# A change to a kernel

A Trainium2 kernel in raw Bass. Each change is traced through the code before it is run; then its result is given, and at the end why.

## The inputs

From the reference program:

~~~python
D_MODEL = 1024
BATCH = 1
SEQ = 1024
DEPTH = 1
DEC_BATCH = 1
DEC_SEQ = 512
PAST_LEN = 128
HEAD_DIM = 64
NA_HEADS = 8
WG_HEADS = 8
WG_KV_HEADS = 2
WG_GROUP = WG_HEADS // WG_KV_HEADS
NA_WIDTH = NA_HEADS * HEAD_DIM
WG_WIDTH = WG_HEADS * HEAD_DIM
WG_KV_WIDTH = WG_KV_HEADS * HEAD_DIM
MIX_WIDTH = NA_WIDTH + WG_WIDTH
IN_WIDTH = 3 * NA_WIDTH + WG_WIDTH + 2 * WG_KV_WIDTH
D_FF = -(-8 * D_MODEL // (3 * 256)) * 256
GRID_W = 64
NA_WIN_ROWS = 8
NA_WIN_COLS = 16
N_META = 16
WINDOW = 128
BLOCK = 128
T5_BUCKETS = 32
T5_MAX_DIST = 128
EPS = 1e-6
NEG_INF = -1e30
SPLITS = (NA_WIDTH, 2 * NA_WIDTH, 3 * NA_WIDTH, 3 * NA_WIDTH + WG_WIDTH,
          3 * NA_WIDTH + WG_WIDTH + WG_KV_WIDTH)
kernel_name = "hybrid_na_swa_encoder"
_drawn_inputs = setup_inputs
def setup_inputs(seed: int = 0) -> dict:
    key = jax.random.key(seed)
    ks = jax.random.split(key, 20)
    f32 = jnp.float32
    def nrm(k, shape, scale):
        return jax.random.normal(k, shape, f32) * scale
    def gain(k, shape):
        return 1.0 + 0.02 * jax.random.normal(k, shape, f32)
    return {
        "x_prompt": nrm(ks[0], (BATCH, SEQ, D_MODEL), 1.0),
        "x_sample": nrm(ks[1], (DEC_BATCH, DEC_SEQ, D_MODEL), 1.0),
        "meta_tokens": nrm(ks[2], (N_META, D_MODEL), 1.0),
        "t5_table": nrm(ks[3], (T5_BUCKETS, WG_HEADS), 0.1),
        "norm1_g": gain(ks[4], (DEPTH, D_MODEL)),
        "w_in": nrm(ks[5], (DEPTH, D_MODEL, IN_WIDTH), D_MODEL ** -0.5),
        "qn_a_g": gain(ks[6], (DEPTH, HEAD_DIM)),
        "kn_a_g": gain(ks[7], (DEPTH, HEAD_DIM)),
        "rpb_a": nrm(ks[8], (DEPTH, NA_HEADS, 2 * NA_WIN_ROWS - 1, 2 * NA_WIN_COLS - 1), 0.1),
        "qn_b_g": gain(ks[9], (DEPTH, HEAD_DIM)),
        "kn_b_g": gain(ks[10], (DEPTH, HEAD_DIM)),
        "sink_b": nrm(ks[11], (DEPTH, WG_HEADS), 0.5),
        "outn_a_g": gain(ks[12], (DEPTH, NA_WIDTH)),
        "outn_b_g": gain(ks[13], (DEPTH, WG_WIDTH)),
        "w_out": nrm(ks[14], (DEPTH, MIX_WIDTH, D_MODEL), MIX_WIDTH ** -0.5),
        "norm2_g": gain(ks[15], (DEPTH, D_MODEL)),
        "w_gate": nrm(ks[16], (DEPTH, D_MODEL, D_FF), D_MODEL ** -0.5),
        "w_up": nrm(ks[17], (DEPTH, D_MODEL, D_FF), D_MODEL ** -0.5),
        "w_down": nrm(ks[18], (DEPTH, D_FF, D_MODEL), D_FF ** -0.5),
    }
def setup_inputs(seed=0):
    import zlib
    import numpy as np
    out = dict(_drawn_inputs(seed))
    spreads = {}
    factors = {'qn_a_g': 4.822,
     'kn_a_g': 5.285,
     'qn_b_g': 4.968,
     'kn_b_g': 4.933,
     'sink_b': 8.0,
     'outn_a_g': 15.765,
     'outn_b_g': 15.586,
     'norm2_g': 5.117,
     't5_table': 3.443,
     'rpb_a': 3.094}
    for name, (base, spread) in spreads.items():
        noise = np.random.default_rng([zlib.crc32(name.encode()), seed]).standard_normal(out[name].shape)
        drawn = base * np.exp(spread * noise) if base else spread * noise
        out[name] = __import__('jax').numpy.asarray(drawn.astype(out[name].dtype))
    for name, factor in factors.items():
        out[name] = (out[name] * factor).astype(out[name].dtype)
    return out
~~~

## The kernel

This version passes the check below. Parts that the changes do not touch are left out, as marked.

~~~python
from contextlib import ExitStack
import numpy as np
import concourse.bass as bass
from concourse import mybir
F32 = mybir.dt.float32
F32R = mybir.dt.float32r
ALU = mybir.AluOpType
ACT = mybir.ActivationFunctionType
P = 128
D = 1024
KT = D // P
SEG = 512
# ... lines 13 to 15 left out
META = 16
# ... lines 17 to 21 left out
WIN = 384
MK = META + 2
# ... lines 24 to 28 left out
SEGS = {"prompt": (0, 1), "sample": (2,)}
PAD_A = 32
LEN_A = 800
LEN_BM = 144
# ... lines 33 to 38 left out
GROUP = 4
# ... lines 40 to 46 left out
def hybrid_encoder_layer(nc, x_prompt, x_sample, meta_tokens, t5_table, norm1_g, w_in, qn_a_g, kn_a_g,
# ... lines 48 to 53 left out
    def at(name, shape, dtype, offset):
        size = 4
        for s in shape[1:]:
            size *= s
        assert offset % 32 == 0 and BASE + offset + size <= END, (name, offset, size)
        return nc.alloc_sbuf_tensor_at(name, list(shape), dtype, offset=BASE + offset)
# ... lines 60 to 72 left out
    eps = r("eps", [P, 1])
    gains = r("gains", [P, 4])
    sink = r("sink", [P, NA])
    block = r("block", [P, NA])
    out_gain = r("out_gain", [P, KT])
    ones = r("ones", [P, 2])
# ... lines 79 to 84 stand in the diff
    spare = at("spare", [P, SLOTS, 2 * SEG], F32, r.offset)
    kall = r("kall", [P, SLOTS, 2 * SEG], F32R)
    kmeta = r("kmeta", [P, SLOTS, MK], F32R)
    v_at = r.offset
# ... lines 89 to 110 left out
    raw = [s(f"raw{i}", [P, SEG + META]) for i in range(2)]
# ... lines 112 to 115 left out
    sq_of, rt_of = [], []
# ... lines 117 to 122 left out
    qs = {"prompt": [[s2(f"qs_p{i}{j}", [P, 2 * SEG], F32R)[:, :] for j in "hl"] for i in range(2)]}
    s2 = Region(v_at + 4 * 1280 * 4)
    qs["sample"] = [[s2(f"qs_s{i}{j}", [P, SEG], F32R)[:, :] for j in "hl"] for i in range(2)]
    qs["sample"] += [[kall[:, 8 + 2 * i + j, SEG:2 * SEG] for j in range(2)] for i in range(2)]
    bias = [s(f"bias{i}", [P, 2 * KEYS + MK + 2 * P]) for i in range(2)]
    early_at = s.offset
# ... lines 129 to 134 stand in the diff
    bd_ = s("bd", [P, 2, 2, GROUP, HD], F32R)
    bd = [bd_[:, i] for i in range(2)]
    bd += [kall[:, 6 + i, SEG:2 * SEG].rearrange("p (j t d) -> p j t d", j=2, d=HD) for i in range(2)]
    negm = s("negm", [P, 2, 8])
    lsum = s("lsum", [P, 2, 8])
# ... lines 140 to 145 stand in the diff
    woh, wol = s("woh", [P, KT, D], F32R), s("wol", [P, KT, D], F32R)
    msh = [s(f"msh{i}", [P, KT, P], F32R) for i in range(2)]
    msl = [s(f"msl{i}", [P, KT, P], F32R) for i in range(2)]
    assert v_at + 3 * 10240 <= s.offset and s.offset + 2 * D * 4 <= v_at + 4 * 10240
    wo_early = [at(f"wo_early{k}", [P, D], F32, (early_at if k < 2 else s.offset) + k % 2 * D * 4)
# ... lines 151 to 188 left out
    with ExitStack() as ctx:
        bank = [ctx.enter_context(nc.psum_tensor(f"bank{i}", [P, 512], F32)) for i in range(8)]
        def sem(name):
            return ctx.enter_context(nc.semaphore(name))
# ... lines 193 to 218 left out
        w_lo = sem("w_lo")
        mm_done = sem("mm_done")
# ... lines 221 to 223 left out
        root_done = sem("root_done")
        recip_done = sem("recip_done")
        normed = sem("normed")
        k_hi = sem("k_hi")
        k_lo = sem("k_lo")
        v_turned = sem("v_turned")
        v_hi = sem("v_hi")
        v_lo = sem("v_lo")
# ... lines 232 to 237 stand in the diff
        q_hi_pool = sem("q_hi_pool")
        q_lo = sem("q_lo")
        q_twin = sem("q_twin")
        q_dup = [sem(f"q_dup{hh}") for hh in range(2)]
        scored = sem("scored")
# ... lines 243 to 315 left out
        def phase_end(eng, k):
            eng.drain().then_inc(phase_done, 1)
            eng.wait_ge(phase_done, 5 * k)
        def product(pe, out, lhs, rhs, start, stop):
            pe.matmul(out, lhs[0], rhs[0], start=start, stop=False, skip_group_check=True)
            pe.matmul(out, lhs[0], rhs[1], start=False, stop=False, skip_group_check=True)
            return pe.matmul(out, lhs[1], rhs[0], start=False, stop=stop, skip_group_check=True)
# ... lines 323 to 329 stand in the diff
            first = 0 if g == 0 else 5 + 4 * (g - 1)
            src = x_of["sample"] if g == 2 else x_of["prompt"]
            t0 = 0 if g == 2 else g * SEG
            tiles = [(first + i, P, i * P, src[t0 + i * P:t0 + (i + 1) * P, :]) for i in range(4)]
            if g == 0:
                tiles.append((first + 4, META, SEG, meta_tokens[:, :]))
            return tiles
        def pairs(eng, body):
# ... lines 338 to 343 left out
            body(8, "kvb", 0)
        def columns(kind, slot, i):
            if kind == "q":
                return i * P + (0 if slot == 0 else 1536)
# ... lines 348 to 353 stand in the diff
            return 5 * g + (i if kind == "kv" else 4)
        def units(g, kind, slot):
            if g == 0 and kind != "q":
                return [(0, SEG // 2, bank[slot], bank[4 + slot]),
                        (SEG // 2, SEG // 2 + META, bank[2 + slot], bank[5])]
            return [(0, SEG, bank[slot], bank[4 + slot])]
# ... lines 360 to 364 left out
        def v_dests(g, kind, i):
            c = 8 if kind == "kvb" else i * 2
            out = []
            if kind == "kvb":
                t0 = 0 if g == 2 else 4 * g
                parts = [(bank[6], 0, P, t0)]
            elif g == 2:
                parts = [(bank[6], 0, P, 0)]
            else:
                parts = [(bank[6 + j], 64 * g, 64, 4 * j) for j in range(2)]
            for b, p0, rows, t0 in parts:
                src = b[0:rows, :].rearrange("p (t f) -> p t f", f=P)
                dst = vhl[p0:p0 + rows, t0:t0 + 4, bass.ds(c, 2), :]
                src = src.rearrange("p t (h d) -> p t h d", d=HD)
# ... lines 379 to 385 stand in the diff
            out = []
            for u0, w, k, c0 in spans:
                for e in range(2):
                    own = slice(64 * e, 64 * e + 64)
                    src = rt[own, u0:u0 + w].rearrange("p (o c) -> p o c", o=1)
                    for half in ((e,) if kind == "kv" else (e, 1 - e)):
                        slot = bass.ds(i * 2 + e, 1) if kind == "kv" else bass.ds(NA + 2 * e + half, 1)
                        if half == e:
                            native = k[own, slot, c0:c0 + w]
                        out.append((src, k[64 * half:64 * half + 64, slot, c0:c0 + w],
                                    k[64 - 64 * half:P - 64 * half, slot, c0:c0 + w], native))
# ... lines 397 to 402 stand in the diff
        def where(n):
            h = n // 8 if n < 128 else 16 + (n - 128) // 4
            return h, n - first_tile(h)
        class Head:
# ... lines 407 to 427 left out
            def q_parts(self):
                out = []
                for j, g in enumerate(SEGS[self.seq]):
                    src = qm[self.own, g, self.chunk, :]
                    if self.group == "B":
                        dst = [q[self.own, j * SEG:(j + 1) * SEG] for q in self.qs]
                    else:
                        src = src.rearrange("p (r t c) -> p t r c", t=self.nt, c=self.cols)
                        dst = [q[self.own, :].rearrange("p (t r c) -> p t r c", t=self.nt,
                                                        c=self.cols)[:, :, 8 * j:8 * j + 8, :]
                               for q in self.qs]
                    out.append((src, *dst))
                return out
# ... lines 441 to 497 left out
        def q_raised(h):
            if 2 <= h < 16:
                return q_hi_pool, h - 1
            return q_hi, h + 1 if h < 2 else h - 13
# ... lines 502 to 550 left out
        def _(sp):
            def norm_first(g, tiles=(0, 1, 2), gain_at=0):
                for k in tiles:
                    m, rows, _, src = norm_tiles(g)[k]
# ... lines 555 to 574 left out
            def lay_out_b(i):
                p0, n, k0, n0, off = (16 * i, 16, MK, WIN, LEN_BM + P - 1) if i < 8 else (0, P, 0, MK, P - 1)
# ... lines 577 to 580 left out
            def weight_loads(g):
                if g == 0:
                    sp.wait_ge(line_out, 16 * 7)
                for it in range(1, 9):
# ... lines 585 to 587 left out
                    for slot in range(2):
                        sp.wait_ge(w_lo, 18 * g + it * 2 + slot - 1)
# ... lines 590 to 642 left out
            def bias_load(h):
                H = Head(h)
                head = H.p * 2 + H.hh
                if H.group == "A":
                    if h % 16 == 0:
                        sp.wait_ge(table_a_out[h // 16], 16 * H.cols)
                    else:
                        wait(sp, bias_ready, max(H.rows_free, h // 16 * 16))
# ... lines 651 to 659 left out
            def double_q(h):
                H = Head(h)
                sp.wait_ge(*q_raised(h))
                sp.dma_start(f32(H.qs[0][H.other, :]), f32(H.qs[0][H.own, :])).then_inc(q_dup[H.hh], 16)
            def store_sums(pair):
                nt = Head(2 * pair).nt
                sp.wait_ge(rt_out, pair + 1)
# ... lines 667 to 672 stand in the diff
                    row = rt_dram[pair, hh * H.nt:hh * H.nt + H.nt, :].rearrange("(o t) q -> o (t q)", o=1)
                    sp.dma_start(H.rinv_q()[64 * hh:64 * hh + 64, :], row.broadcast_to((64, H.nt * P))
                                 ).then_inc(rt_spread[pair % 2], 16)
            def lay_out_a1(c):
                R, W = GEO["sample"]
# ... lines 678 to 681 left out
            def attention_first(seq):
                first = HEADS_OF[seq][0]
                sp.wait_ge(w_lo, 36 if seq == "prompt" else 54)
                sp.dma_start(mask_a[:, :, :], c_mask_a[first // 16]).then_inc(att_const, 16)
                bias_load(first)
            def attention_loads(seq):
                first, end = HEADS_OF[seq]
                ahead = Head(first).ahead
# ... lines 690 to 692 left out
                for h in range(first, end):
# ... lines 694 to 705 left out
                    if h in (25, 27):
                        sp.wait_ge(bias_ready, 24)
                        wo_load(0 if h == 25 else 1)
                if seq == "prompt":
                    sp.wait_ge(scored, first_tile(end - 1))
                    norm_first(2, (0, 1), 2)
                store_sums(end // 2 - 1)
                if seq == "prompt":
                    sp.wait_ge(scored, first_tile(end))
                    norm_first(2, (2,), 2)
                spread_sums(end // 2 - 1)
            sp.wait_ge(w_lo, 18)
            first_weights(1)
            norm_rest(1)
# ... lines 720 to 726 stand in the diff
            norm_rest(2)
# ... lines 728 to 734 stand in the diff
            def ffn_load(raw, cols, s_in, c):
                sp.dma_start(raw[:, :, :], cols[:, :, bass.ds(c * 2 * P, 2 * P)]).then_inc(s_in, 16)
            def ffn_down(pair):
                for j in range(2):
                    sp.dma_start(draw[j][:, :], w_down[0, bass.ds((pair * 2 + j) * P, P), :]).then_inc(down_in, 16)
# ... lines 740 to 769 left out
            sp.wait_ge(o_done, TILES["sample"][1] // GROUP)
# ... lines 771 to 775 left out
            x_tiles = [x_of[q].rearrange("(t p) d -> p t d", p=P) for q in ("prompt", "sample")]
# ... lines 777 to 794 left out
        def _(pool):
            pool.memset(line_a[:, :], 0.0).then_inc(line_zero, 1)
            def project(g):
                def weight_lo(it):
                    for slot in range(2):
                        pool.wait_ge(w_hi, 18 * g + it * 2 + slot + 1)
                        pool.tensor_tensor(wl[slot][:, :, :], wraw[slot][:, :, :], f32(wh[slot][:, :, :]),
                                           ALU.subtract).then_inc(w_lo, 1)
                def body(it, kind, i):
                    if kind != "kvb":
                        weight_lo(it + 1)
# ... lines 806 to 813 stand in the diff
                for src, hi, _ in H.q_parts():
                    op = pool.tensor_copy(hi, src)
                op.then_inc(q_hi_pool, 1)
            def lower_q(h):
                H = Head(h)
                pool.wait_ge(*q_raised(h))
                for src, hi, lo in H.q_parts():
                    op = pool.tensor_tensor(lo, src, f32(hi), ALU.subtract)
                op.then_inc(q_lo, 1)
                pool.wait_ge(q_lo, h + 1)
            def masks(h):
# ... lines 825 to 828 left out
                if H.group == "B":
# ... lines 830 to 834 left out
                    op.then_inc(bias_ready, 1)
# ... lines 836 to 842 left out
                op.then_inc(bias_ready, 1)
            def meta_values(h):
                H = Head(h)
                wait(pool, o_done, H.bd_free // GROUP)
                for j, src in enumerate((vmh, vml)):
                    v = f32(src[:, H.v_col:H.v_col + HD]).rearrange("p (o d) -> p o d", o=1)
                    own = block[:, GROUP * j:GROUP * j + GROUP].rearrange("p (t o) -> p t o", o=1)
# ... lines 850 to 852 left out
            def scale_pair(pair):
                pool.wait_ge(rt_spread[pair % 2], 32 * (pair // 2 + 1))
                pool.wait_ge(o_out, first_tile(2 * pair + 2) // GROUP)
# ... lines 856 to 858 left out
            def mix_lo(i, slot):
                waits_apart(pool, (ms_hi, i * 2 + slot + 1))
                pool.tensor_tensor(msl[slot][:, :, :], mix_tile(i, slot), f32(msh[slot][:, :, :]),
                                   ALU.subtract).then_inc(ms_lo, 1)
# ... lines 863 to 866 left out
                pool.tensor_copy(pmeta[:, g % 2, :].rearrange("p (t m) -> p t m", m=META),
                                 logit[:, first:first + GROUP, 0:META]).then_inc(meta_kept, 1)
# ... lines 869 to 880 stand in the diff
                    if h > first and seq == "prompt":
                        keep_meta(H.first // GROUP - 1)
                    raised = first < h < end - ahead and q_raised(h + ahead)[0] is q_hi_pool
                    if raised:
                        pool.wait_ge(meta_kept, H.first // GROUP)
                        raise_q(h + ahead)
                        pool.wait_ge(*q_raised(h + ahead))
# ... lines 888 to 891 left out
                    if first < h < end - ahead:
                        pool.wait_ge(bias_ready, h + ahead + 1)
# ... lines 894 to 920 left out
            def down_low(c):
                for j in range(2):
                    pool.wait_ge(down_hi, c * 2 + j + 1)
                    pool.tensor_tensor(dl[j][:, :], draw[j][:, :], f32(dh[j][:, :]), ALU.subtract).then_inc(down_lo, 1)
# ... lines 925 to 939 left out
        def _(act):
# ... lines 941 to 948 left out
            def norm(g):
# ... lines 950 to 964 left out
                phase_end(act, END_OF[f"norm{g}"])
            def weight_hi(g, it, slot, free):
                act.wait_ge(w_in_sem[slot], 16 * (9 * g + it + 1))
# ... lines 968 to 976 stand in the diff
                    normed_slots = (0, 1) if kind == "q" else (0,)
                    j0 = normed_number(g, kind, 0, i)
                    if isinstance(it, int) and it == 0:
                        wait(act, v_turned, 5 * g)
                        wait(act, k_lo, 5 * g)
                    for slot in range(2):
# ... lines 983 to 985 left out
                        else:
                            act.wait_ge(mm_done, 18 * g + it * 2 + slot + 1)
                        wait(act, normed, j0 - 1 if kind == "q" and slot == 0 and not isinstance(i, int) else j0)
                        if slot in normed_slots:
                            for u0, w, b, _ in us:
# ... lines 991 to 996 stand in the diff
                            for j, (_, _, b, _) in enumerate(us):
                                src, dst = b[:, 0:n], raw[1][:, j * n:(j + 1) * n]
# ... lines 999 to 1009 left out
                    for slot in normed_slots:
                        act.wait_ge(mean_done, j0 + slot + 1)
                        if kind != "q":
                            wait(act, k_lo, v_number(g, kind, i))
# ... lines 1014 to 1019 stand in the diff
                            op = act.activation(hi, src, ACT.Copy)
                        if g == 0:
# ... lines 1022 to 1041 stand in the diff
                act.wait_ge(maxed, n + 1)
                act.activation(x, x, ACT.Exp, bias=negm[:, h % 2, t:t + 1], scale=-1.0,
                               accum_out=lsum[:, h % 2, t:t + 1]).then_inc(expd, 1)
            def raise_p(n):
# ... lines 1046 to 1049 left out
                act.activation(turned_to(pth, n), bank[2 + n % 2][:, 0:k * P].rearrange("p (k c) -> p k c", c=P),
                               ACT.Copy).then_inc(p_hi, 1)
            def raise_meta(g):
# ... lines 1053 to 1055 left out
                act.activation(pmhl[0:64, g % 2, :], bank[3][0:64, WIN:WIN + P], ACT.Copy).then_inc(m_hi, 1)
            def copy_out(g):
                h, t = where(g * GROUP)
                act.wait_ge(o_done, g + 1)
                for src, dst in Head(h).o_parts(t // GROUP, 1):
                    op = act.activation(dst, src, ACT.Copy)
                op.then_inc(o_half, 1)
            def attention(seq):
# ... lines 1064 to 1071 stand in the diff
                    pair = pair_beside(n - 1, seq)
                    if pair is not None:
                        rows = 2 * Head(2 * pair).nt
                        act.wait_ge(rt_turned, pair + 1)
                        act.wait_ge(p_turned, min(n, n1))
                        wait(act, rt_stored, 16 * pair)
                        act.activation(rt_sb[0:rows, :], bank[2][0:rows, WIN:WIN + P], ACT.Copy
                                       ).then_inc(rt_out, 1)
                    if n % GROUP == 2 and n0 <= n - 6 < n1:
                        raise_meta((n - 6) // GROUP)
                    if n0 <= n - 1 < n1:
# ... lines 1083 to 1088 stand in the diff
                            stage_q(h + ahead, True)
            act.wait_ge(eps_ready, 1)
# ... lines 1091 to 1098 left out
            def mix_split(i, slot, first=False):
                if not first:
                    act.wait_ge(mix_mm, (i - 1) * 4 + slot * 2 + 2)
                act.activation(msh[slot][:, :, :], mix_tile(i, slot), ACT.Copy).then_inc(ms_hi, 1)
# ... lines 1103 to 1133 left out
            for k in range(KT):
# ... lines 1135 to 1137 left out
                act.activation(woh[:, k, :], wo_raw(k), ACT.Copy, scale=out_gain[:, k:k + 1]).then_inc(wo_hi, 1)
# ... lines 1139 to 1160 left out
            def standing_high(n, raw, i):
# ... lines 1162 to 1164 left out
                act.activation(sth[:, i, :, :], standing(raw, i), ACT.Copy).then_inc(st_hi, 1)
            def moving_high(g, i):
# ... lines 1167 to 1169 left out
                act.activation(mvh[:, i, :, :], moving(g, i), ACT.Copy).then_inc(mv_hi, 1)
            def block21(n, raw, s_in, c):
                act.wait_ge(s_in, (c + 1) * 16)
                wait(act, st_lo_dve, n * 2)
                act.activation(A21_OR_S2, quarters(raw)[1, 0], ACT.Copy).then_inc(a21_out, 1)
            def down_high(c):
                act.wait_ge(down_in, (c + 1) * 32)
                wait(act, down_mm, c * 8)
                for j in range(2):
                    act.activation(dh[j][:, :], draw[j][:, :], ACT.Copy).then_inc(down_hi, 1)
            def first_product(n):
                act.wait_ge(prod, n * 7 + 1)
                wait(act, comb, n * 5 - 4)
                act.activation(e1[:, :], X, ACT.Copy).then_inc(e_done, 1)
# ... lines 1184 to 1186 left out
            def act_high(c):
                wait(act, down_mm, c * 8)
                for j in range(2):
                    act.wait_ge(m_done, c * 4 + 3 + j)
                    act.activation(acth[:, j, :], act_f[:, j, :], ACT.Copy).then_inc(act_hi, 1)
# ... lines 1192 to 1243 left out
        def _(dve):
            dve.memset(eps[:, :], EPS).then_inc(eps_ready, 1)
# ... lines 1246 to 1256 left out
            def norm_scale(g, m, rows):
                dve.wait_ge(g_in, 16 * (g + 1))
                dve.wait_ge(rms_done, m + 1)
                dve.reciprocal(rms[0:rows, m:m + 1], rms[0:rows, m:m + 1]).then_inc(rinv_done, 1)
                dve.wait_ge(rinv_done, m + 1)
                x = xt[g][m % 3][0:rows, :]
                dve.scalar_tensor_tensor(out=x, in0=x, scalar=rms[0:rows, m:m + 1], in1=g1[g][0:rows, :],
                                         op0=ALU.mult, op1=ALU.mult).then_inc(xn_done, 1)
            def norm(g):
                tiles = norm_tiles(g)
                def evac(m, rows, c0):
                    for b in range(2):
# ... lines 1269 to 1273 left out
                        dve.tensor_tensor(htl[sl], src, f32(hth[sl]), ALU.subtract).then_inc(turned_lo, 1)
# ... lines 1275 to 1278 left out
                        evac(*tiles[k - 1][:3])
                evac(*tiles[-1][:3])
# ... lines 1281 to 1289 stand in the diff
                    for slot in (0, 1) if kind == "q" else (0,):
                        j = normed_number(g, kind, slot, i)
                        us = units(g, kind, slot)
                        dve.wait_ge(root_done, j + 1)
                        for u0, w, _, _ in us:
                            op = dve.reciprocal(rt[slot][:, u0:u0 + w], rt[slot][:, u0:u0 + w])
                        op.then_inc(recip_done, 1)
                        dve.wait_ge(recip_done, j + 1)
# ... lines 1298 to 1306 left out
                        op.then_inc(normed, 1)
                    if kind != "q":
                        dve.wait_ge(v_hi, v_number(g, kind, i) + 1)
                        for src, hi, lo in v_dests(g, kind, i):
                            op = dve.tensor_tensor(lo, src, f32(hi), ALU.subtract)
                        if g == 0:
                            c = 4 * P if kind == "kvb" else i * P
                            op = dve.tensor_tensor(vml[:, bass.ds(c, P)], bank[5][:, 0:P],
                                                   f32(vmh[:, bass.ds(c, P)]), ALU.subtract)
                        op.then_inc(v_lo, 1)
                        dve.wait_ge(k_hi, v_number(g, kind, i) + 1)
                        for x, _, lo, native in k_parts(g, kind, i):
# ... lines 1319 to 1326 stand in the diff
                w = H.width(t)
                if t == 0:
                    dve.wait_ge(bias_ready, h + 1)
# ... lines 1330 to 1332 left out
                dve.wait_ge(scored, n + 1)
                dve.tensor_tensor_reduce(logit[:, n % (2 * GROUP), 0:w], bank[n % 2][:, 0:w], H.bias_of(t),
                                         -1.0, 3e38, ALU.add, ALU.min, negm[:, h % 2, t:t + 1]).then_inc(maxed, 1)
            def lower_p(n):
# ... lines 1337 to 1339 left out
                dve.tensor_tensor(turned_to(ptl, n), bank[2 + n % 2][:, 0:k * P].rearrange("p (k c) -> p k c", c=P),
                                  f32(turned_to(pth, n)), ALU.subtract).then_inc(p_lo, 1)
# ... lines 1342 to 1347 left out
            def lower_meta(g):
# ... lines 1349 to 1351 left out
                dve.tensor_tensor(pm[64:P, :], bank[3][0:64, WIN:WIN + P], f32(pm[0:64, :]), ALU.subtract
                                  ).then_inc(m_lo, 1)
# ... lines 1354 to 1376 stand in the diff
                        lower_p(n - 2)
                        h, t = where(n - 2)
                        if t == Head(h).nt - 1:
# ... lines 1380 to 1382 left out
                            dve.reciprocal(rinv[:, c:c + t + 1], lsum[:, h % 2, 0:t + 1]).then_inc(inv_done, 1)
# ... lines 1384 to 1398 left out
            for k in range(KT):
                dve.wait_ge(wo_hi, k + 1)
                dve.scalar_tensor_tensor(out=wol[:, k, :], in0=wo_raw(k), scalar=out_gain[:, k:k + 1],
                                         in1=f32(woh[:, k, :]), op0=ALU.mult, op1=ALU.subtract).then_inc(wo_lo, 1)
            def normed2(i, slot, first):
# ... lines 1404 to 1406 left out
                dve.reciprocal(r_, r_).then_inc(y_inv, 1)
# ... lines 1408 to 1410 left out
                dve.scalar_tensor_tensor(out=xn[slot][:, :],
                                         in0=y[:, bass.ds(tile_, 1), :].rearrange("p o c -> p (o c)"),
                                         scalar=r_, in1=g2[:, :], op0=ALU.mult, op1=ALU.mult).then_inc(xn2_done, 1)
# ... lines 1414 to 1417 left out
            def group_inverses(i, slot):
                dve.wait_ge(o_root, i * 2 + slot + 1)
                dve.reciprocal(group_rms[slot][:, :], group_rms[slot][:, :]).then_inc(o_inv, 1)
                dve.wait_ge(o_inv, i * 2 + slot + 1)
            def mix_adds(i, slot, half):
# ... lines 1423 to 1425 left out
                for group in range(2):
# ... lines 1427 to 1431 left out
                    op.then_inc(mix_add if group else mix_part, 1)
# ... lines 1433 to 1449 left out
            def weight_sums(n, raw):
# ... lines 1451 to 1453 left out
                dve.tensor_tensor(a[1, 0], a[0, 0], A21_OR_S2, ALU.subtract).then_inc(s_done, 1)
                dve.wait_ge(s_done, n * 4 + 2)
                dve.tensor_tensor(A21_OR_S2, S1, a[0, 0], ALU.subtract).then_inc(s_done, 1)
                wait(dve, st_lo_pool, n * 5)
                dve.wait_ge(s_done, n * 4 + 3)
                dve.tensor_tensor(sum4[:, :, :], a[0, 1], A21_OR_S2, ALU.subtract).then_inc(s_done, 1)
# ... lines 1460 to 1463 left out
            def token_sum(g, n):
# ... lines 1465 to 1470 left out
                dve.tensor_tensor(t[i], a, b, ALU.subtract).then_inc(t_done, 1)
# ... lines 1472 to 1486 left out
            def times(c, n, i):
# ... lines 1488 to 1493 left out
                dve.tensor_tensor(a_, X if i < 0 else (Y, Z, W)[i], a_, ALU.mult).then_inc(m_done, 1)
            def act_low(c, j):
                dve.wait_ge(act_hi, c * 2 + j + 1)
                dve.tensor_tensor(actl[:, j, :], act_f[:, j, :], f32(acth[:, j, :]), ALU.subtract).then_inc(act_lo, 1)
# ... lines 1498 to 1594 left out
        def _(pe):
# ... lines 1596 to 1603 left out
            def norm(g):
                if g == 2:
                    pe.wait_ge(o_out, TILES["prompt"][1] // GROUP)
# ... lines 1607 to 1614 left out
                        op.then_inc(turned, 1)
                if g == 0:
# ... lines 1617 to 1623 stand in the diff
                        for k in range(KT):
                            rhs = (hth[:, k, u0:u0 + w], htl[:, k, u0:u0 + w])
                            op = product(pe, b[:, 0:w], (wh[slot][:, k, :], wl[slot][:, k, :]), rhs,
# ... lines 1627 to 1632 stand in the diff
                        if not (first and g == 0):
                            wait(pe, root_done, j - 1 if kind == "q" and not first else
                                       normed_number(g, kind, 0, i))
                        if first:
                            wait(pe, v_lo, 5 * g)
                        if g == 0 and kind != "q":
                            wait(pe, v_lo, v_number(g, kind, i))
# ... lines 1640 to 1643 left out
                    else:
                        v = v_number(g, kind, i)
                        waits_apart(pe, (v_copied, v + 1), (v_lo, v))
                        for src, rows, b, c0 in v_turns(g, kind):
                            op = pe.transpose(b[0:rows, c0:c0 + P], src, ident[:, :])
                        if g == 0:
                            pe.wait_ge(root_done, normed_number(g, kind, 0, i) + 1)
                            op = pe.transpose(bank[5][:, 0:P], vtm[:, :], ident[:, :])
                        op.then_inc(v_turned, 1)
                def pair(it, kind, i, before, first=False):
# ... lines 1654 to 1658 left out
                pair(0, "q", 0, None, True)
                with pe.Fori(1, 4) as i:
                    pair(i, "q", i, ("q", i - 1))
                pair(4, "kv", 0, ("q", 3))
                with pe.Fori(1, 4) as i:
# ... lines 1664 to 1675 stand in the diff
                    else:
                        pe.wait_ge(q_dup[H.hh], double_count(h))
# ... lines 1678 to 1684 left out
                pe.matmul(S[:, 0:MK], q[1], met, start=False, stop=True, skip_group_check=True).then_inc(scored, 1)
# ... lines 1686 to 1691 left out
            def turn_sums(pair):
                nt = Head(2 * pair).nt
                pe.wait_ge(inv_done, 2 * pair + 2)
# ... lines 1695 to 1716 left out
            def attention(seq):
                n0, n1 = TILES[seq]
                pe.wait_ge(q_zero, 1 if seq == "prompt" else 2)
                for n in range(n0 - 1, n1 + 5):
# ... lines 1721 to 1724 left out
                    if n0 <= m < n1:
                        h, t = where(m)
                        chunks = len(blocks_of_tile(t, Head(h).nt))
                    duo, side = (n - 4) // 2, n % 2
# ... lines 1729 to 1734 stand in the diff
                            wait(pe, o_out, max(2 * duo // GROUP - 3, n0 // GROUP))
                    pair = pair_beside(m, seq)
                    beside = m % GROUP == 1 and n0 <= m - 5 < n1
# ... lines 1738 to 1768 left out
            def mix(i, first, before, last=False):
                for slot in range(2):
# ... lines 1771 to 1773 left out
                    if first and slot == 0:
                        pe.wait_ge(o_out, TILES["sample"][1] // GROUP)
# ... lines 1776 to 1874 left out
    for q, seq in enumerate(("prompt", "sample")):
        R, W = GEO[seq]
# ... lines 1877 to 1912 left out
        args.append(nc.dram_tensor(name, a.shape, mybir.dt.from_np(a.dtype), kind="ExternalInput").ap())
# ... lines 1914 to 1918 left out
~~~

## The check

Each version is built for the chip and then run in the instruction-level simulator with its race detector on. The run must end, and the outputs must be finite and agree with the reference within bounds. A version can fail by a data race, a semaphore race, a deadlock, NaN or inf, wrong values, a read of memory that it has not written, or a refusal by the build. The simulator fills memory that was never written with NaN and refuses most reads of bytes that still belong to an earlier tile.

## Change 1, to the kernel above

~~~diff
--- before.py
+++ after.py
@@ -79,6 +79,7 @@
     ssq = r("ssq", [P, 13])
     rms = r("rms", [P, 13])
     group_rms = [r(f"group_rms{i}", [P, 2]) for i in range(2)]
+    warm = r("warm", [P, 1])
     small = r.offset
     qm = r("qm", [P, NSEG, KT, SEG])
     qm_at = [small + g * KT * SEG * 4 for g in range(NSEG)]
@@ -129,6 +130,7 @@
     bias_rows = s("bias_rows", [P, 3, WIN])
     mask_a = s("mask_a", [P, 3, WIN])
     assert early_at == wraw_at and s.offset <= wraw_at + 2 * KT * P * 4 + 1024
+    sq_kv = at("sq_kv", [P, SEG], F32, s.offset)
     logit = s("logit", [P, 2 * GROUP, KEYS])
     pth, ptl = s("pth", [P, RING, 8, P], F32R), s("ptl", [P, RING, 8, P], F32R)
     pmhl = s("pmhl", [P, 2, P], F32R)
@@ -140,6 +142,7 @@
     rinv = s("rinv", [P, 16])
     pmeta = s("pmeta", [P, 2, GROUP * META])
     rt_sb = s("rt_sb", [16, P])
+    rt_kv = at("rt_kv", [P, SEG], F32, s.offset)
     rinv_q = s("rinv_q", [P, 2 * SEG])
     assert BASE + s.offset <= END
     s = Region(qm_at[2] + KT * SEG * 4)
@@ -232,6 +235,7 @@
         att_const = sem("att_const")
         q_zero = sem("q_zero")
         b_zero = sem("b_zero")
+        kb_inv = sem("kb_inv")
         bias_in = [sem(f"bias_in{i}") for i in range(3)]
         bias_ready = sem("bias_ready")
         q_hi = sem("q_hi")
@@ -323,7 +327,7 @@
         def f32(ap):
             return ap.bitcast(F32)
         END_OF = {}
-        order = ["norm0", "norm1", "proj1", "norm2", "proj2"]
+        order = ["norm0", "norm1", "norm2"]
         for i, name in enumerate(order):
             END_OF[name] = i + 1
         def norm_tiles(g):
@@ -348,6 +352,10 @@
             if kind == "kv":
                 return i * P + (512 if slot == 0 else 1024)
             return 2048 if slot == 0 else 2176
+        def squares(g, kind):
+            if g and kind == "kvb":
+                return [sq_kv], [rt_kv]
+            return sq_of[g // 2], rt_of[g // 2]
         def normed_number(g, kind, slot, i):
             return 13 * g + (2 * i + slot if kind == "q" else i + 8 if kind == "kv" else 12)
         def v_number(g, kind, i):
@@ -379,7 +387,7 @@
                 out.append((src, dst[:, :, :, 0:HD], dst[:, :, :, HD:2 * HD]))
             return out
         def k_parts(g, kind, i):
-            rt = rt_of[g // 2][0]
+            rt = squares(g, kind)[1][0]
             spans = [(0, SEG, kall, 0 if g == 2 else g * SEG)]
             if g == 0:
                 spans.append((SEG, META, kmeta, 0))
@@ -397,6 +405,7 @@
             return out
         HEADS = [(a, p, hh) for a in range(4) for p in range(4) for hh in range(2)]
         TILES = {"prompt": (0, 128), "sample": (128, 192)}
+        SEQ_OF = {1: "prompt", 2: "sample"}
         HEADS_OF = {"prompt": (0, 16), "sample": (16, 32)}
         def first_tile(h):
             return 8 * h if h < 16 else 128 + 4 * (h - 16)
@@ -667,6 +676,8 @@
                 sp.dma_start(rt_dram[pair, 0:2 * nt, :], rt_sb[0:2 * nt, :]).then_inc(rt_stored, 16)
             def spread_sums(pair):
                 H = Head(2 * pair)
+                if pair in (0, 8):
+                    sp.wait_ge(k_lo, 10 if pair == 0 else 15)
                 sp.wait_ge(o_scaled, H.rinv_free)
                 sp.wait_ge(rt_stored, 16 * (pair + 1))
                 for hh in range(2):
@@ -720,7 +731,6 @@
             phase_end(sp, END_OF["norm1"])
             weight_loads(1)
             attention_first("prompt")
-            phase_end(sp, END_OF["proj1"])
             attention_loads("prompt")
             sp.wait_ge(o_done, TILES["prompt"][1] // GROUP)
             first_weights(2)
@@ -728,7 +738,6 @@
             phase_end(sp, END_OF["norm2"])
             weight_loads(2)
             attention_first("sample")
-            phase_end(sp, END_OF["proj2"])
             attention_loads("sample")
             gate_cols = w_gate[0].rearrange("(k p) c -> p k c", p=P)
             up_cols = w_up[0].rearrange("(k p) c -> p k c", p=P)
@@ -806,8 +815,6 @@
                 weight_lo(0)
                 phase_end(pool, END_OF[f"norm{g}"])
                 pairs(pool, body)
-                if g:
-                    phase_end(pool, END_OF[f"proj{g}"])
             def raise_q(h):
                 H = Head(h)
                 pool.wait_ge(scored, H.q_free)
@@ -869,12 +876,13 @@
             def attention(seq):
                 first, end = HEADS_OF[seq]
                 ahead = Head(first).ahead
-                lower_q(first)
+                for h in range(first, first + ahead + 1):
+                    pool.wait_ge(w_lo, 36 if seq == "prompt" else 54)
+                    lower_q(h)
                 pool.wait_ge(att_const, 16 * (first // 16 + 1))
+                pool.wait_ge(mm_done, 36 if seq == "prompt" else 54)
                 for h in range(first, first + ahead):
                     masks(h)
-                    pool.wait_ge(bias_ready, h + 1)
-                    lower_q(h + 1)
                 meta_values(first)
                 for h in range(first, end):
                     H = Head(h)
@@ -968,9 +976,16 @@
                 if free:
                     act.wait_ge(mm_done, 18 * g + it * 2 + slot - 1)
                 act.activation(wh[slot][:, :, :], wraw[slot][:, :, :], ACT.Copy).then_inc(w_hi, 1)
+            def stage_q(h, free):
+                H = Head(h)
+                if free:
+                    act.wait_ge(scored, H.q_free)
+                for src, hi, _ in H.q_parts():
+                    op = act.activation(hi, src, ACT.Copy)
+                op.then_inc(q_hi, 1)
             def project(g):
-                sq, rt = sq_of[g // 2], rt_of[g // 2]
                 def body(it, kind, i):
+                    sq, rt = squares(g, kind)
                     if g == 0 and kind == "kvb":
                         for m, rows, _, _ in norm_tiles(1)[:3]:
                             norm_root(1, m, rows)
@@ -991,6 +1006,11 @@
                                 act.activation(raw[slot][:, u0:u0 + w], b[:, 0:w], ACT.Copy)
                                 op = act.activation(sq[slot][:, u0:u0 + w], b[:, 0:w], ACT.Square)
                             op.then_inc(squared, 1)
+                            if g and kind == "kvb":
+                                first = HEADS_OF[SEQ_OF[g]][0]
+                                act.wait_ge(k_lo, 5 * g + 4)
+                                for h in range(first, first + Head(first).ahead + 1):
+                                    stage_q(h, False)
                         else:
                             wait(act, v_turned, v_number(g, kind, i))
                             n = SEG // len(us)
@@ -1014,6 +1034,8 @@
                         for u0, w, _, mb in units(g, kind, slot):
                             op = act.activation(rt[slot][:, u0:u0 + w], mb[:, 0:w], ACT.Sqrt, bias=eps[:, :])
                         op.then_inc(root_done, 1)
+                    if g and kind == "kvb":
+                        act.activation(warm[:, :], eps[:, :], ACT.Exp)
                     if kind != "q":
                         act.wait_ge(v_turned, v_number(g, kind, i) + 1)
                         for src, hi, _ in v_dests(g, kind, i):
@@ -1022,20 +1044,13 @@
                             c = 4 * P if kind == "kvb" else i * P
                             op = act.activation(vmh[:, bass.ds(c, P)], bank[5][:, 0:P], ACT.Copy)
                         op.then_inc(v_hi, 1)
+                        if g and kind == "kvb":
+                            return
                         act.wait_ge(normed, j0 + 1)
                         for x, hi, _, _ in k_parts(g, kind, i):
                             op = act.activation(hi, x, ACT.Copy)
                         op.then_inc(k_hi, 1)
                 pairs(act, body)
-                if g:
-                    phase_end(act, END_OF[f"proj{g}"])
-            def stage_q(h, free):
-                H = Head(h)
-                if free:
-                    act.wait_ge(scored, H.q_free)
-                for src, hi, _ in H.q_parts():
-                    op = act.activation(hi, src, ACT.Copy)
-                op.then_inc(q_hi, 1)
             def exponent(n):
                 h, t = where(n)
                 x = logit[:, n % (2 * GROUP), 0:Head(h).width(t)]
@@ -1064,8 +1079,6 @@
                 first, end = HEADS_OF[seq]
                 n0, n1 = TILES[seq]
                 ahead = Head(first).ahead
-                for h in range(first, first + ahead + 1):
-                    stage_q(h, False)
                 for n in range(n0, n1 + 8):
                     if n < n1:
                         exponent(n)
@@ -1083,6 +1096,13 @@
                         raise_p(n - 1)
                     if n % GROUP == 3 and n0 <= n - 11 < n1:
                         copy_out((n - 11) // GROUP)
+                    if 6 <= n - n0 < 10:
+                        g = SEGS[seq][-1]
+                        act.wait_ge(normed, 13 * g + 13)
+                        x, hi, _, _ = k_parts(g, "kvb", 0)[n - n0 - 6]
+                        op = act.activation(hi, x, ACT.Copy)
+                        if n - n0 == 9:
+                            op.then_inc(k_hi, 1)
                     if n < n1:
                         h, t = where(n)
                         if t == 2 and first < h < end - ahead and q_raised(h + ahead)[0] is q_hi:
@@ -1281,9 +1301,22 @@
                 if g == 0:
                     line_sums()
                 phase_end(dve, END_OF[f"norm{g}"])
+            def first_queries(seq):
+                first = HEADS_OF[seq][0]
+                for i, q in enumerate(qs[seq]):
+                    op = dve.memset(f32(q[1][64 - 64 * (i % 2):P - 64 * (i % 2), :]), 0.0)
+                op.then_inc(q_zero, 1)
+                for h in (first, first + 1):
+                    H = Head(h)
+                    dve.wait_ge(*q_raised(h))
+                    dve.tensor_copy(H.qs[0][H.other, :], H.qs[0][H.own, :]).then_inc(q_twin, 1)
             def project(g):
-                sq, rt = sq_of[g // 2], rt_of[g // 2]
                 def body(it, kind, i):
+                    if g and kind == "kvb":
+                        dve.wait_ge(k_lo, 5 * g + 4)
+                        first_queries(SEQ_OF[g])
+                        return
+                    sq, rt = squares(g, kind)
                     if g == 0 and kind == "kvb":
                         for m, rows, _, _ in norm_tiles(1)[:3]:
                             norm_scale(1, m, rows)
@@ -1319,8 +1352,31 @@
                             op = dve.tensor_tensor(lo, x, f32(native), ALU.subtract)
                         op.then_inc(k_lo, 1)
                 pairs(dve, body)
-                if g:
-                    phase_end(dve, END_OF[f"proj{g}"])
+            def last_value(g):
+                dve.wait_ge(v_hi, 5 * g + 5)
+                for src, hi, lo in v_dests(g, "kvb", 0):
+                    op = dve.tensor_tensor(lo, src, f32(hi), ALU.subtract)
+                op.then_inc(v_lo, 1)
+            def last_keys(g, k):
+                c = slice(k * P, k * P + P)
+                dve.wait_ge(root_done, 13 * g + 13)
+                op = dve.reciprocal(rt_kv[:, c], rt_kv[:, c])
+                if k < 3:
+                    op.then_inc(kb_inv, 1)
+                    dve.wait_ge(kb_inv, 3 * (g - 1) + k + 1)
+                else:
+                    op.then_inc(recip_done, 1)
+                    dve.wait_ge(recip_done, 13 * g + 13)
+                op = dve.scalar_tensor_tensor(out=rt_kv[:, c], in0=raw[0][:, c], scalar=gains[:, 3:4],
+                                              in1=rt_kv[:, c], op0=ALU.mult, op1=ALU.mult)
+                if k == 3:
+                    op.then_inc(normed, 1)
+            def last_keys_low(g, k):
+                dve.wait_ge(k_hi, 5 * g + 5)
+                x, _, lo, native = k_parts(g, "kvb", 0)[k]
+                op = dve.tensor_tensor(lo, x, f32(native), ALU.subtract)
+                if k == 3:
+                    op.then_inc(k_lo, 1)
             def highest(n):
                 h, t = where(n)
                 H = Head(h)
@@ -1354,23 +1410,26 @@
             def attention(seq):
                 n0, n1 = TILES[seq]
                 first = HEADS_OF[seq][0]
-                for i, q in enumerate(qs[seq]):
-                    op = dve.memset(f32(q[1][64 - 64 * (i % 2):P - 64 * (i % 2), :]), 0.0)
-                op.then_inc(q_zero, 1)
-                for h in (first, first + 1):
-                    H = Head(h)
-                    dve.wait_ge(*q_raised(h))
-                    dve.tensor_copy(H.qs[0][H.other, :], H.qs[0][H.own, :]).then_inc(q_twin, 1)
+                dve.wait_ge(mm_done, 36 if seq == "prompt" else 54)
                 for h in range(first, first + Head(first).ahead + 1):
                     for k in range(3):
                         b_ = Head(h).bias_kind(k, MK)
                         dve.memset(b_[:, 0:META], 0.0)
                         op = dve.memset(b_[:, META:MK], MASKED)
                 op.then_inc(b_zero, 1)
+                g = SEGS[seq][-1]
                 dve.wait_ge(b_zero, 1 if seq == "prompt" else 2)
                 for n in range(n0, n1 + 9):
+                    if n == n0 + 5:
+                        dve.wait_ge(normed, 13 * g + 13)
                     if n < n1:
                         highest(n)
+                    if n == n0:
+                        last_value(g)
+                    if 1 <= n - n0 < 5:
+                        last_keys(g, n - n0 - 1)
+                    if 11 <= n - n0 < 15:
+                        last_keys_low(g, n - n0 - 11)
                     if n % GROUP == 3 and n0 <= n - 7 < n1:
                         lower_meta((n - 7) // GROUP)
                     if n0 <= n - 2 < n1:
@@ -1617,7 +1676,6 @@
                     line_products()
                 phase_end(pe, END_OF[f"norm{g}"])
             def project(g):
-                sq, rt = sq_of[g // 2], rt_of[g // 2]
                 def products(it, kind, i, slot):
                     pe.wait_ge(w_lo, 18 * g + it * 2 + slot + 1)
                     for u0, w, b, _ in units(g, kind, slot):
@@ -1627,6 +1685,7 @@
                                          k == 0, k == KT - 1)
                     op.then_inc(mm_done, 1)
                 def after(kind, i, slot, first=False):
+                    sq = squares(g, kind)[0]
                     if kind == "q" or slot == 0:
                         j = normed_number(g, kind, slot, i)
                         pe.wait_ge(squared, j + 1)
@@ -1664,12 +1723,12 @@
                     pair(i + 4, "kv", i, ("kv", i - 1))
                 pair(8, "kvb", 0, ("kv", 3))
                 after("kvb", 0, 1)
-                if g:
-                    phase_end(pe, END_OF[f"proj{g}"])
             def scores(n):
                 h, t = where(n)
                 H = Head(h)
                 if t == 0:
+                    if h % 8 == 0:
+                        pe.wait_ge(k_lo, 5 * SEGS[H.seq][-1] + (4 if H.group == "A" else 5))
                     pe.wait_ge(q_lo, h + 1)
                     if h % 16 < 2:
                         pe.wait_ge(q_twin, h % 16 + 1 + h // 16 * 2)
@@ -1729,6 +1788,9 @@
                     summed = n0 // 2 <= duo < n1 // 2
                     if summed:
                         h, t = where(2 * duo)
+                        if 2 * duo == n0:
+                            pe.wait_ge(v_lo, 5 * SEGS[seq][-1] + 5)
+                            pe.wait_ge(root_done, 13 * SEGS[seq][-1] + 13)
                         pe.wait_ge(p_lo, 2 * duo + 2)
                         fresh = t % GROUP == 0 and side == 0
                         if fresh:
~~~

### Trace

1. Hunks in order.
 - Adds `warm` [P,1] in `r`. Adds `sq_kv` [P,512], placed at the start of `logit`, and `rt_kv` [P,512], placed on the first half of `rinv_q`. Adds semaphore `kb_inv`.
 - Removes "proj1" and "proj2" from `order`. `squares()` chooses `sq_kv`/`rt_kv` for g>0 "kvb", and `k_parts` uses it. Adds `SEQ_OF`.
 - SP: `spread_sums` waits on `k_lo` for pairs 0 and 8, and the proj phase ends go.
 - Pool: the proj phase end goes. `lower_q` runs for all first heads, then a wait on `mm_done` 36/54, then `masks`.
 - ACT: `stage_q` moves into the kvb body. Adds the `warm` Exp. The kvb key copies move to tiles 6 to 9 of attention.
 - DVE: `first_queries` takes the kvb slot. `last_value`, `last_keys` and `last_keys_low` run inside attention, which begins with an `mm_done` wait.
 - PE: no proj phase end. `scores` waits on `k_lo`, and the first value sum waits on `v_lo` and `root_done`.

2. Phase counter. `phase_end` adds one per engine and waits for `5 * k`. The names are now norm0=1, norm1=2, norm2=3. Both removed names disappear from SP, Pool, ACT, DVE and PE, so each printed phase still collects five increments.

3. ACT in kvb, g=1. `raw[0]` and `sq_kv` are filled, then `squared` rises. Next comes `act.wait_ge(k_lo, 5 * g + 4)`, which is 9: five from g=0 and four from kv 0..3. Those last four need `k_hi` from ACT's own earlier bodies, so the wait can be met. With ahead 1, `stage_q` makes heads 0 and 1, giving `q_hi` = 2. `q_raised(0)` and `q_raised(1)` ask for 1 and 2. For head 16 it asks for h-13=3, the next increment in the sample.

4. Could `qs` overwrite something still in use in the projection? The query buffers' placement and the old `sq_of`/`rt_of` lie partly in omitted lines. `k_lo` 9 covers every earlier norm: the mean matmul leads to `mean_done`, then `root_done`, then DVE's `normed`, then k. The kvb norm no longer uses the old squares. For `wh` or `hth` the base of `s2` decides, and it is left out.

5. DVE in kvb: `dve.wait_ge(k_lo, 9)`, then memsets of the opposite halves of `q[1]`, then copies after `q_hi` 1 and 2. Pool's `lower_q` writes the own halves, so they are disjoint. `q_zero` reaches 1, then 2 in the sample, as PE expects. `q_twin` rises to 2, then 4. For h=16 PE asks `0+1+2` = 3, and 17 asks 4.

6. Pool. Formerly `lower_q(first)`, then each `lower_q(h + 1)`; now the same heads run in one loop, so `q_lo` counts are unchanged. `masks` follows `mm_done` 36, so bias writes do not overtake the weight products. The removed `bias_ready` self-wait stood between masks of different heads. The lines that would show a shared buffer are omitted, and bias consumers still wait on `bias_ready`.

7. `sq_kv` on `logit` slot 0. ACT writes it and PE reads it for the mean. The first overwrite is DVE's `highest(n0)` after `scored`. PE issues the mean before `scores`, and the Trainium skill states that matmuls start and complete in program order, so `scored` closes this. For g=2, the norm2 phase separates the prompt's last logit use. Below it, `bias_rows` and `mask_a` take 4608 bytes each, 9216 = 8192+1024, which exactly meets the assert. What lay behind that extent during the projection is omitted.

8. `rt_kv` on `rinv_q`. ACT's Sqrt writes it; DVE inverts and scales it, ACT copies it, and DVE subtracts. The next foreign writer is the SP broadcast of pair 0, held by `k_lo` 10. That tenth increment comes from `last_keys_low(g, 3)`, after the last read. Later pairs follow in SP order. Pair 8 waits for 15. Before g=2's Sqrt, the pool's last scaling has passed the norm2 phase with a drain. Closed.

9. Key chunks. At n-n0 = 1..4, k = 0..3 over columns 0:128 up to 384:512. `kb_inv` targets are 1,2,3 for g=1 and 4,5,6 for g=2. Chunk 3 uses `recip_done` 13g+13, and the kvb norm number is 13g+12, so the count matches. The Trainium skill warns that VectorE's DRAIN does not protect a same-engine read after write; each reciprocal has its wait. At n0+5, `dve.wait_ge(normed, 13 * g + 13)` covers the scaled tile. `gains[:, 3:4]` fits the fourth of the four gains, though the line that loads them is omitted.

10. Key halves. `k_parts` for g>0 kvb yields one span × 2 e × 2 halves = 4 parts, so indices 0..3 are valid. ACT emits them at n-n0 6..9 after `normed`, and `k_hi` becomes 5g+5 on the last. DVE does the low parts at 11..14 after that count. PE first reads these slots at h=8 (tile 64), or h=24 (tile 160), under `k_lo` 10 or 15. Group A at h=0 or 16 needs 9 or 14, and g=0's keys are older. Closed.

11. Banks. kvb keys are in bank 0, values in bank 1, the mean in bank 4, turned values in bank 6. Scores of tile 0 reuse bank 0 after PE waited on `squared`; tile 1 reuses bank 1 after `v_copied`. Value sums could collide with ACT's root read of bank 4 or DVE's read of bank 6. Before the first sum PE waits for `v_lo` 10 and `root_done` 26. `v_lo` comes from `last_value` after `v_hi`, so ACT's bank 6 read is finished too. P transposes use banks 2 and 3, unused by g=1 kvb.

12. Deadlock test for the prompt. PE finishes kvb with `v_lo` only 9. Scores 0 need `k_lo` 9, `q_lo` 1, `q_twin` 1, none dependent on attention. Pool masks need `mm_done` 36, and DVE's zeroing waits on the same. DVE highest(0) follows, then `last_value` needs `v_hi` 10 from ACT's project, which needs the value turn alone. PE's first sum at n=4 needs `v_lo` 10 from DVE iteration 0 and `p_lo` 2 from iteration 3. ACT iteration 6 needs `normed` from DVE iteration 4; DVE iteration 11 needs ACT iteration 9. All edges point backwards.

13. SP after the removed barrier: `bias_load(1)` may run earlier. `attention_first` already loads head 0 and the mask under `w_lo` 36, and SP order keeps that wait before head 1. Omitted lines 690 to 692 cannot be checked.

14. `warm`: ACT reads `eps`, written before `eps_ready`, and writes its own column; nobody reads it. `raw[0]` must survive to DVE iteration 4. `warm` moves later allocations slightly; the total is not formable.

15. Weighing. No printed count, lifetime or bank fails. The riskiest new access is the Sqrt into `rt_kv` on `rinv_q`, closed by the `k_lo` waits in `spread_sums`. Residual risk is the omitted placement under `qs_p`, `sq_kv` and `rt_kv` while the last products still run. The forecast is a pass.

Verdict before the run: it passes the check (chance of passing: 77 in 100).

### Result

The version passed the check. It also gave the right result on a Trainium2 chip.

## Why change 1 passed

A near version failed with a data race:

~~~text
RaceCondition: Single-core race (core 0)
WRITE(qs_p0l_108) without proper synchronization with prior op READ(rt_p0_101) which is DVE instruction #158, but this WRITE is only synchronized with DVE instructions through #154.
Prior Instruction I-6133 : DVE TensorTensor out=[dt.float32r@kall_64_set:R[DVE_tmp_6148][[12288, 64], [1, 512]]] in=[dt.float32@rt_p0_101_set+33792:[[528, 64], [1, 512]], dt.float32@kall_64_set:R[DVE_tmp_6142][[12288, 64], [1, 512]]] op=AluOpType.subtract  update:S[k_lo]++1
Current Instruction I-6152 : DVE Memset out=[dt.float32@qs_p0l_108_set+65536:[[1024, 64], [1, 1024]]] mode=Const constant=0 
~~~

From that version to this one:

~~~diff
--- before.py
+++ after.py
@@ -1314,4 +1314,5 @@
                 def body(it, kind, i):
                     if g and kind == "kvb":
+                        dve.wait_ge(k_lo, 5 * g + 4)
                         first_queries(SEQ_OF[g])
                         return
@@ -1420,4 +1421,6 @@
                 dve.wait_ge(b_zero, 1 if seq == "prompt" else 2)
                 for n in range(n0, n1 + 9):
+                    if n == n0 + 5:
+                        dve.wait_ge(normed, 13 * g + 13)
                     if n < n1:
                         highest(n)
~~~

The tightest place is the start of `first_queries`. DVE memsets the `q[1]` halves of the query buffers there, and the near version's message shows that `qs_p0l` lies over `rt_p0`, which the key-low subtractions read. In the near version `first_queries(SEQ_OF[g])` came with no wait before it. ACT's own `act.wait_ge(k_lo, 5 * g + 4)` guards ACT's copies, not DVE's memset. The message names that pair: DVE instruction #158, a subtract reading `rt_p0` with update `k_lo` ++1, and the Memset of `qs_p0l`, ordered only with DVE through #154.

The added `dve.wait_ge(k_lo, 5 * g + 4)` is 9 for g=1: five increments from g=0 and four from the kv bodies, the last one carried by such a subtract. The kvb norm no longer touches the old buffer, since `squares` gives it `rt_kv`. The other wait in that diff, on `normed` at `n0 + 5`, comes later in DVE's program than this memset, so it has no part in the reported pair. Before the change, `phase_end(dve, ...)` for proj1, with its drain and all-engine count, stood between the two.

The deciding rule comes from the message: the checker wants the later write on the same engine synchronized with the earlier read. The Trainium skill describes the DRAIN between VectorE operations and measures stale results for a read after a write. It reports no test of this write after read, so harm on the chip from the near version is not run.

The trace in hindsight. The forecast was right. Steps 3 to 5 decided it: `k_lo` 9 before queries are laid over the old roots. Step 5 quotes the DVE wait but tests only the two query halves against each other; step 4 gives the reason. Step 12 is false in "none dependent on attention": `q_lo` 1 comes from `lower_q` inside Pool's `attention`, ahead of its `mm_done` wait, so no cycle follows. Step 15 names the Sqrt into `rt_kv` as the riskiest new access, but the near version failed at the memset in `first_queries`. Steps 4, 6, 7, 13 and 14 rested partly on left-out lines: the `s2` base, the masks' buffers, `KEYS`, SP's loads and the place of `raw`. The pass settles those doubts for the simulator, and the chip gave the right result.

To carry over. When an all-engine phase end is removed and a buffer laid over a scratch tile is now written earlier, check that each writing engine is ordered after the tile's last reader, for example by a wait on its completion count, by a wait on a count raised behind such a wait (as `q_hi` is here), or by a drain, with an all-engine count where the reader ran on another engine; check it even when that reader ran on the same engine, as on DVE here.
